# A change to a kernel

A Trainium2 kernel in Tile. Each change is traced through the code before it is run; then its result is given, and at the end why.

## The inputs

From the reference program:

~~~python
D_MODEL = 1024
BATCH = 1
SEQ = 512
DEPTH = 2
HEAD_DIM = 64
N_MEM = 256
MEM_HEADS = 4
CROSS_WIDTH = MEM_HEADS * HEAD_DIM
MIX_WIDTH = 12 * HEAD_DIM
ATTN_WIDTH = MIX_WIDTH + CROSS_WIDTH
EPS = 1e-6
NEG = -1e30
MLA_HEADS = 12
MLA_Q_RANK = 384
MLA_KV_RANK = 256
MLA_NOPE = 64
MLA_ROPE = 32
MLA_V = 64
MLA_QK = MLA_NOPE + MLA_ROPE
ROPE_THETA = 10000.0
Q_BLOCK = 128
MLA_IN = MLA_Q_RANK + MLA_KV_RANK + MLA_ROPE + CROSS_WIDTH
SWA_Q_HEADS = 12
SWA_KV_HEADS = 4
SWA_GROUP = SWA_Q_HEADS // SWA_KV_HEADS
WINDOW = 128
SWA_IN = (SWA_Q_HEADS + 2 * SWA_KV_HEADS) * HEAD_DIM + CROSS_WIDTH
D_FF = 4 * D_MODEL
N_MLA_LAYERS = (DEPTH + 1) // 2
N_SWA_LAYERS = DEPTH // 2
DEPTH_2 = 1
CONV_WIDTH_A = D_MODEL // 2
CONV_K = 3
N_HEADS = 8
N_KV_GROUPS = 2
HEADS_PER_GROUP = N_HEADS // N_KV_GROUPS
ATTN_WIDTH_2 = N_HEADS * HEAD_DIM
KV_WIDTH = N_KV_GROUPS * HEAD_DIM
CMP_BLOCK = 32
CMP_STRIDE = 16
SEL_BLOCK = 64
N_SEL = 16
WINDOW_2 = 512
N_NSA_BRANCH = 3
D_FF_2 = 2816
def setup_inputs(seed=0):
    out = dict(first_inputs(seed))
    for name, value in second_inputs(seed + 1).items():
        if name != "x":
            out[name + "_2"] = value
    return out
def setup_inputs(seed=0):
    import zlib
    import numpy as np
    out = dict(_drawn_inputs(seed))
    spreads = {}
    factors = {'attn_norm_g': 5.722,
     'mem_norm_g': 8.0,
     'mla_q_norm_g': 8.0,
     'mla_kv_norm_g': 8.0,
     'swa_sinks': 21.64,
     'norm1_g_2': 3.039,
     'q_norm_g_2': 31.841,
     'k_norm_g_2': 32.543,
     'cmp_k_pe_2': 23.021,
     'cmp_v_pe_2': 31.632,
     'norm2_g_2': 14.154,
     'ffn_conv_b_2': 20.921}
    for name, (base, spread) in spreads.items():
        noise = np.random.default_rng([zlib.crc32(name.encode()), seed]).standard_normal(out[name].shape)
        drawn = base * np.exp(spread * noise) if base else spread * noise
        out[name] = __import__('jax').numpy.asarray(drawn.astype(out[name].dtype))
    for name, factor in factors.items():
        out[name] = (out[name] * factor).astype(out[name].dtype)
    return out
~~~

## The kernel

This version passes the check below. Parts that the changes do not touch are left out, as marked.

~~~python
import heapq
import math
from contextlib import ExitStack, contextmanager
import numpy as np
import concourse.bass as bass
import concourse.tile as tile
from concourse import mybir
from concourse._compat import with_exitstack
FT = mybir.dt.float32
FR = mybir.dt.float32r
I32 = mybir.dt.int32
AF = mybir.ActivationFunctionType
OP = mybir.AluOpType
P = 128
S = 512
KD = 8
NMEM = 256
EPS = 1e-6
BIG = -1e30
CHUNK = 512
# ... lines 21 to 29 stand in the diff
MLP_ORDER = [("up", 0), ("up", 1), ("dn", 0), ("up", 2), ("dn", 1), ("up", 3), ("dn", 2), ("dn", 3)]
FFN_BLOCKS = [(0, 8), (8, 16), (16, 22)]
FFN_ORDER = [("up", 0), ("up", 1), ("dn", 0), ("up", 2), ("dn", 1), ("dn", 2)]
# ... lines 33 to 53 stand in the diff
        add(f"uq_r{g}", 3, 128, lambda a, g=g: uq(a)[:, 4 * g:4 * g + 4, 64:].reshape(384, 128))
        add(f"ukv_v{g}", 2, 256, lambda a, g=g: ukv(a)[:, 4 * g:4 * g + 4, 64:].reshape(256, 256))
        for p in (2 * g, 2 * g + 1):
            add(f"uq_n{p}", 3, 128, lambda a, p=p: uq(a)[:, 2 * p:2 * p + 2, :64].reshape(384, 128))
            add(f"ukv_k{p}", 2, 128, lambda a, p=p: ukv(a)[:, 2 * p:2 * p + 2, :64].reshape(256, 128))
    def tail(i):
        for m in range(KD):
            add(f"wo{i}_{m}", KD, 128, cols("w_o", i, m * 128, m * 128 + 128))
        for kind, b in MLP_ORDER:
            for m in range(8):
                if kind == "up":
                    t = b * 8 + m
                    add(f"up{i}_{t}", KD, 128, cols("mlp_w_up", i, t * 128, t * 128 + 128))
                else:
                    add(f"dn{i}_{b}_{m}", 8, 128,
                        lambda a, b=b, m=m: a["mlp_w_down"][i][b * 1024:b * 1024 + 1024, m * 128:m * 128 + 128])
    tail(0)
    for m in range(2):
        add(f"swa_k{m}", KD, 128, cols("swa_w_in", 0, 768 + m * 128, 896 + m * 128))
    add("swa_v", KD, 256, cols("swa_w_in", 0, 1024, 1280))
    for m in range(2):
        add(f"swa_x{m}", KD, 128, cols("swa_w_in", 0, 1280 + m * 128, 1408 + m * 128))
    for m in range(6):
        add(f"swa_q{m}", KD, 128, cols("swa_w_in", 0, m * 128, m * 128 + 128))
    tail(1)
    for key, c0 in (("kc", 2048), ("vc", 2176), ("ksl", 2304), ("kwn", 2560)):
        add(f"n_{key}", KD, 128, cols("w_in_2", 0, c0, c0 + 128))
# ... lines 81 to 84 left out
    for m in range(4):
        add(f"n_q{m}", KD, 128, cols("w_in_2", 0, 1536 + m * 128, 1664 + m * 128))
    for m in range(4):
        for key, c0 in (("ac", 512), ("ax", 1024), ("ab", 0)):
            add(f"n_{key}{m}", KD, 128, cols("w_in_2", 0, c0 + m * 128, c0 + m * 128 + 128))
    for m in range(KD):
        for j in range(2):
            c0 = 2840 + 1024 * j + 128 * m
            add(f"n_g{j}_{m}", KD, 128, cols("w_in_2", 0, c0, c0 + 128))
            add(f"n_o{j}_{m}", 4, 128, cols(("w_a_out_2", "w_b_out_2")[j], 0, m * 128, m * 128 + 128))
    for m in range(KD):
        add(f"n_wo{m}", KD, 128, cols("w_o_2", 0, m * 128, m * 128 + 128))
    for kind, b in FFN_ORDER:
        t0, t1 = FFN_BLOCKS[b]
        if kind == "up":
            for t in range(t0, t1):
                for j in range(2):
                    c0 = 2816 * j + 128 * t
                    add(f"f_u{j}_{t}", KD, 128, cols("w_ffn_in_2", 0, c0, c0 + 128))
        else:
            for m in range(KD):
                add(f"f_d{b}_{m}", t1 - t0, 128,
                    lambda a, t0=t0, t1=t1, m=m: a["w_ffn_out_2"][0][t0 * 128:t1 * 128, m * 128:m * 128 + 128])
    return plan
def _weight_layout():
# ... lines 110 to 124 stand in the diff
def pack_weights(a):
# ... lines 126 to 136 stand in the diff
       ("conv_a_w_2", 12), ("ffn_conv_w_2", 66), ("ffn_conv_b_2", 22)]
VOFF = {}
_n = 0
for _k, _c in VEC:
    VOFF[_k] = _n
    _n += _c
# ... lines 143 to 146 left out
def pack_vec(a):
    parts = []
    for name, n in VEC:
        parts.append(np.asarray(a[name], np.float32).reshape(n, P).T)
    parts.append(np.broadcast_to(a["swa_sinks"].reshape(1, 12), (P, 12)))
    g = a["q_norm_g_2"].reshape(64, 1)
    parts.append(np.concatenate([g, g], axis=0))
    for b in (1, 2):
        g = a["k_norm_g_2"][0, b].reshape(64, 1)
        parts.append(np.concatenate([g, g], axis=0))
# ... lines 157 to 196 left out
class View:
    def __init__(self, tile, ids, dtype, ops):
        self.tile, self.ids, self.dtype, self.ops = tile, ids, dtype, ops
        self.shape = ids.shape
# ... lines 201 to 204 left out
    def bitcast(self, dtype):
        return self._next(self.ids, lambda r: r.bitcast(dtype), dtype)
# ... lines 207 to 222 left out
class LazyTile:
    def __init__(self, pool, shape, dtype, name, tag, bufs, whole):
        self.pool, self.shape, self.dtype, self.name, self.tag, self.bufs = pool, shape, dtype, name, tag, bufs
        self.whole = whole
        self.n = int(np.prod(shape[1:]))
        self.t = None
        self.writes, self.reads = [], []
        self.first = self.last = None
        self.slot, self.slot_time = None, 0.0
# ... lines 232 to 245 left out
class Slots:
    def __init__(self, pool):
        self.pool, self.slots = pool, {}
# ... lines 249 to 281 left out
class Recorder:
    def __init__(self, trace, name):
        self.trace, self.name = trace, name
# ... lines 285 to 288 left out
class Trace:
    def __init__(self, nc):
        self.real_nc = nc
        self.ops = []
        self.bias = 0
        for name in ENGINES:
            setattr(self, name, Recorder(self, name))
    @contextmanager
    def later(self, n):
        self.bias += n
        yield
        self.bias -= n
    def add(self, name, method, args, kw):
        o = Op()
        o.bias = self.bias
        o.i, o.eng, o.method, o.args, o.kw = len(self.ops), name, method, args, kw
        writes = [args[0]] + ([kw["accum_out"]] if "accum_out" in kw else [])
        reads = [v for v in args[1:] if isinstance(v, View)]
        reads += [v for k, v in kw.items() if k != "accum_out" and isinstance(v, View)]
        writes = [v for v in writes if isinstance(v, View)]
        if method == "matmul" and not kw.get("start"):
            reads = reads + [args[0]]
        o.reads, o.writes = reads, writes
        eng = ENGINES[name]
        preds = set()
        def hit(x, y):
            return x[0] < y[1] and y[0] < x[1] and x[2] < y[3] and y[2] < x[3]
        for vs, is_w in ((reads, False), (writes, True)):
            for v in vs:
                t, b = v.tile, v.box()
                if t.first is None:
                    t.first = o.i
                t.last = o.i
                for j, c in t.writes:
                    if j != o.i and hit(b, c):
                        preds.add(j)
                if is_w:
                    for j, c in t.reads:
                        if j != o.i and hit(b, c):
                            preds.add(j)
        for v in reads:
            v.tile.reads.append((o.i, v.box()))
        for v in writes:
            t, b = v.tile, v.box()
            t.writes = [w for w in t.writes if not (b[0] <= w[1][0] and b[1] >= w[1][1] and b[2] <= w[1][2] and b[3] >= w[1][3])]
            t.reads = [w for w in t.reads if w[0] == o.i or not (b[0] <= w[1][0] and b[1] >= w[1][1] and b[2] <= w[1][2] and b[3] >= w[1][3])]
            t.writes.append((o.i, b))
        o.preds = preds
        out_costs = writes if writes else [v for v in reads]
        o.cost = _op_cost(eng, method, args, kw, reads, out_costs)
        o.eng = eng
        self.ops.append(o)
# ... lines 341 to 348 left out
    def schedule(self):
        ops = self.ops
# ... lines 351 to 368 left out
        for key, ts in tiles.items():
# ... lines 370 to 378 left out
        cur = 0
# ... lines 380 to 417 left out
        self.finish = 0.0
        cand = {e: None for e in engt}
        while len(order) < n:
            for e in engt:
                cand[e] = pick(e)
            st, i, e = min((c[0], c[1], e) for e, c in cand.items() if c is not None)
            heapq.heappop(ready[e] or future[e])
            o = ops[i]
            for t in o.tiles:
                if t.slot is None:
                    t.slot = heapq.heappop(free[t.key])[1]
                    if t.first > cur:
                        load[t.key][cur:t.first] += 1
# ... lines 431 to 433 left out
            order.append(i)
            done[i] = True
            while cur < n and done[cur]:
                cur += 1
# ... lines 438 to 444 left out
            for t in o.tiles:
                t.left -= 1
                t.slot_time = max(t.slot_time, vis)
                if t.left == 0:
                    heapq.heappush(free[t.key], (t.slot_time, t.slot))
                    if t.last >= cur:
                        load[t.key][cur:t.last + 1] -= 1
            for k, q in parked.items():
                while q and blocked(ops[q[0]]) is None:
                    offer(ops[heapq.heappop(q)])
            self.finish = max(self.finish, o.end)
        return order
    def set_priority(self):
# ... lines 458 to 464 stand in the diff
        self.l = [None] * len(src)
        self.acc = None
# ... lines 467 to 480 stand in the diff
        self.finish()
    def finish(self):
        self.RT = self.net.rstd_cols(self.acc, self.d, self.name)
        self.R = self.net.bcast_rows(self.RT, self.n, self.name)
class Boundary:
    def __init__(self, net):
        nc = net.nc
        self.net = net
        self.gf = net.gains("final_norm_g", 0, KD)
        self.gg = net.sm("gg", 8)
        nc.vector.tensor_tensor(self.gg, net.vec("final_norm_g", 0, KD), net.vec("norm1_g_2", 0, KD), op=OP.mult)
        self.h, self.l = [None] * KD, [None] * KD
        self.acc = [None, None]
    def tile(self, m):
        net, nc = self.net, self.net.nc
        x = net.X[m]
        self.h[m], self.l[m] = net.split_scaled(x, self.gg[:, m:m + 1], "bs")
        for j in range(2):
            kw = {"scale": self.gf[m]} if j else {}
            if self.acc[j] is None:
                self.acc[j] = net.pg("bacc")
                nc.scalar.activation(self.acc[j], x, AF.Square, **kw)
            else:
                q = net.pg("bq")
                nc.scalar.activation(q, x, AF.Square, **kw)
                nc.gpsimd.tensor_tensor(self.acc[j], self.acc[j], q, op=OP.add)
    def finish(self):
        net, nc = self.net, self.net.nc
        rf = net.rstd_cols(self.acc[0], 1024, "bf")
        p = net.ps("t")
        for b in range(4):
            net.mm(p[:, b:b + 1], self.acc[1][:, b * P:(b + 1) * P], net.ones[:, 0:1], True, True)
        v = net.sm("bv")
        nc.vector.tensor_tensor(v, p[:, :4], rf, op=OP.mult)
        nc.vector.tensor_tensor(v, v, rf, op=OP.mult)
        nc.vector.tensor_scalar(v, v, 1.0 / 1024, EPS, op0=OP.mult, op1=OP.add)
        r1 = net.rsqrt(v, "br")
        self.RT = net.keep("bRT", [P, 4])
        nc.vector.tensor_tensor(self.RT, r1, rf, op=OP.mult)
        self.Rf = net.bcast_rows(rf, S, "bf")
        self.R = net.bcast_rows(self.RT, S, "bt")
    def residual(self):
        net = self.net
        for m in range(KD):
            net.nc.vector.scalar_tensor_tensor(net.X[m], net.X[m], self.gf[m], self.Rf, op0=OP.mult, op1=OP.mult)
class Net:
    def __init__(self, ctx, tc, aps):
        self.tc, self.a = tc, aps
        self.nc = Trace(tc.nc)
        self.plan, self.blocks, self.chunks, _, self.keyk = _weight_layout()
        self.cpool = Slots(ctx.enter_context(tc.tile_pool(name="cst", bufs=1)))
        self.wpool = Slots(ctx.enter_context(tc.tile_pool(name="wts", bufs=1)))
        self.pages = Slots(ctx.enter_context(tc.tile_pool(name="pages", bufs=1)))
        self.small = Slots(ctx.enter_context(tc.tile_pool(name="small", bufs=1)))
        self.psum = Slots(ctx.enter_context(tc.tile_pool(name="psum", bufs=1, space=bass.MemoryType.PSUM)))
# ... lines 536 to 544 stand in the diff
    def keep(self, name, shape, dt=FT):
        return LazyTile(self.cpool, tuple(shape), dt, self.nm(name), None, 1, False).view()
    def pg(self, name, dt=FT, n=512):
        tag, bufs = ("pgr", NFR) if dt == FR else ("pgf", NFT)
        return LazyTile(self.pages, (P, n), dt, self.nm(name), tag, bufs, False).view()
    def sm(self, name, n=4, dt=FT):
        return LazyTile(self.small, (P, n), dt, self.nm(name), f"sm{n}", 24 if n <= 8 else 3, False).view()
    def ps(self, tag):
        return LazyTile(self.psum, (P, 512), FT, self.nm("ps" + tag), "ps" + tag, PSB[tag], True).view()
    def wtile(self, name, tag, bufs, dt):
        return LazyTile(self.wpool, (P, CHUNK), dt, name, tag, bufs, False).view()
    def load_chunk(self, i):
        nc = self.nc
        off, n = self.chunks[i]
        w = self.a["w"]
        raw = self.wtile(f"wr{i}", "raw", RAWBUFS, FT)
        nc.sync.dma_start(raw[:, :n], bass.AP(tensor=w.tensor, offset=w.offset + off, ap=[[n, P], [1, n]]))
        h = self.wtile(f"wh{i}", "h", WBUFS, FR)
        l = self.wtile(f"wl{i}", "l", WBUFS, FR)
        nc.scalar.copy(h[:, :n], raw[:, :n])
        eng = nc.gpsimd if self.pool_chunk(i) else nc.vector
        eng.tensor_tensor(l[:, :n], raw[:, :n], h[:, :n].bitcast(FT), op=OP.subtract)
        self.wtiles[i] = (h, l)
    def pool_chunk(self, i):
        return self.first_key[i].startswith(POOL_KEYS)
    def W(self, key, k):
        ch, off, c = self.blocks[key, k]
        if ch not in self.wtiles:
            self.load_chunk(ch)
        h, l = self.wtiles[ch]
# ... lines 575 to 585 stand in the diff
    def split(self, src, name):
        nc = self.nc
        n = src.shape[-1]
        h = self.pg(name + "h", FR)[:, :n]
        l = self.pg(name + "l", FR)[:, :n]
        nc.scalar.copy(h, src)
        nc.vector.tensor_tensor(l, src, h.bitcast(FT), op=OP.subtract)
        return h, l
    def vec(self, name, i=0, n=1):
        o = VOFF[name] + i
        return self.vecs[:, o:o + n]
    def gains(self, name, i0, n):
        return [self.vec(name, i0 + j) for j in range(n)]
# ... lines 599 to 613 stand in the diff
        nb = acc.shape[-1] // P
        p = self.ps("t")
        for b in range(nb):
            self.mm(p[:, b:b + 1], acc[:, b * P:(b + 1) * P], self.ones[:, 0:1], True, True)
        v = self.sm(name + "v", nb)
        nc.vector.tensor_scalar(v, p[:, :nb], 1.0 / d, EPS, op0=OP.mult, op1=OP.add)
        return self.rsqrt(v, name)
    def bcast_rows(self, rt, n, name):
        nc = self.nc
        dg = self.pg(name + "dg")
        for b in range(n // P):
            nc.vector.tensor_scalar(dg[:, b * P:(b + 1) * P], self.ident, rt[:, b:b + 1], None, op0=OP.mult)
        p = self.ps("t")
        self.mm(p[:, :n], self.ones, dg[:, :n], True, True)
# ... lines 628 to 641 stand in the diff
                    self.mm(o, h, xh[k], k == order[0], False)
                    self.mm(o, h, xl[k], False, False)
                    self.mm(o, l, xh[k], False, k == order[-1])
            for (key, m, ev), p in zip(grp, pss):
                ev(p)
    def dense_tm(self, key, c, xh, xl, nt, ev):
        kk = self.keyk[key]
        for t in range(nt):
            p = self.ps("d")
            o = p[:, :c]
            ts = slice(t * P, t * P + P)
            for k in range(kk):
                h, l = self.W(key, k)
                self.mm(o, xh[k][:, ts], h, k == 0, False)
                self.mm(o, xh[k][:, ts], l, False, False)
                self.mm(o, xl[k][:, ts], h, False, k == kk - 1)
            ev(t, p)
    def setup(self):
        nc = self.nc
        self.vecs = self.keep("vecs", [P, NV])
        self.cst = self.keep("cstt", [P, NCST])
# ... lines 663 to 686 stand in the diff
        with nc.later(600):
            nc.sync.dma_start(self.posr, bass.AP(tensor=pr.tensor, offset=pr.offset, ap=[[0, P], [1, S]]))
            nc.sync.dma_start(self.posc, self.a["posc"])
    def swap_rows(self, u, n):
        r = self.pg("swap")
        for a in range(0, P, n):
            b = a ^ n
            self.nc.sync.dma_start(r[a:a + n], u[b:b + n])
        return r
    def rope_tables(self, posr, icol, scol, name):
        nc = self.nc
        v = nc.vector
        ang = self.pg(name + "ang")
        k = self.pg(name + "k")
        v.tensor_copy(ang, posr)
        v.tensor_scalar(ang, ang, icol, None, op0=OP.mult)
        magic = 12582912.0
        v.tensor_scalar(k, ang, 1.0 / (2.0 * math.pi), magic, op0=OP.mult, op1=OP.add)
        v.tensor_scalar(k, k, magic, None, op0=OP.subtract)
        c1 = 6.28125
        c2 = float(np.float32(np.floor((2 * math.pi - c1) * 2.0 ** 22) / 2.0 ** 22))
        c3 = float(np.float32(2 * math.pi - c1 - c2))
        for c in (c1, c2, c3):
            v.scalar_tensor_tensor(ang, k, -c, ang, op0=OP.mult, op1=OP.add)
        lim = 3.1415925
        v.tensor_scalar(ang, ang, -lim, lim, op0=OP.max, op1=OP.min)
        sin = self.pg(name + "sin")
        cos = self.pg(name + "cos")
        nc.scalar.activation(sin, ang, AF.Sin)
        nc.scalar.activation(cos, ang, AF.Sin, scale=0.5)
        v.tensor_tensor(cos, cos, cos, op=OP.mult)
# ... lines 718 to 727 stand in the diff
            vf = self.pg(f"memv{i}")
            def kev(m):
# ... lines 730 to 736 stand in the diff
    def qstack(self, src, name):
        nc = self.nc
        out = []
        for j in range(2):
            a, b = slice(64 * j, 64 * j + 64), slice(64 - 64 * j, 128 - 64 * j)
            q = self.pg(name, FR)
            nc.scalar.copy(q[a], src[a])
            nc.vector.tensor_tensor(q[b], src[a], q[a].bitcast(FT), op=OP.subtract)
            out.append(q)
        return out
    def kstack(self, src, k1, k2):
        nc = self.nc
        for j in range(2):
            a, b = slice(64 * j, 64 * j + 64), slice(64 - 64 * j, 128 - 64 * j)
            nc.scalar.copy(k1[j][a], src[a])
            nc.scalar.copy(k1[j][b], src[a])
            nc.vector.tensor_tensor(k2[j][a], src[a], k1[j][a].bitcast(FT), op=OP.subtract)
            nc.vector.tensor_tensor(k2[j][b], src[a], k1[j][a].bitcast(FT), op=OP.subtract)
    def soft(self, p, n, mask, sc, init, nm, sm, dst):
        nc = self.nc
        nc.vector.tensor_tensor_reduce(dst, p, mask, scale=-sc, scalar=init, op0=OP.add, op1=OP.min,
                                       accum_out=nm)
        nc.scalar.activation(dst, dst, AF.Exp, bias=nm, scale=-1.0, accum_out=sm)
    def pt_bank(self, pieces):
        nc = self.nc
        t = self.ps("t")
# ... lines 763 to 766 left out
        h = self.pg("pth", FR)
        l = self.pg("ptl", FR)
# ... lines 769 to 776 left out
    def vsplit(self, p, nh, rt, name):
        nc = self.nc
        v = self.pg(name, FR).split(P)
        ps = p[:, :nh * 64].split(64)
# ... lines 781 to 796 left out
    def cross_scores(self, q, kk):
        nc = self.nc
        nm, sm = self.sm("nm"), self.sm("sum")
        pp = [self.pg("cp") for _ in range(2)]
        dst = [pp[t // 2][:, (t % 2) * 256:(t % 2) * 256 + 256] for t in range(4)]
        for t in range(4):
            p = self.ps("s")
            self.mm(p[:, :256], q[:, t * P:t * P + P], kk[:, :256], True, False)
            self.mm(p[:, :256], q[:, t * P:t * P + P], kk[:, 256:], False, True)
            self.soft(p[:, :256], 256, self.cmask[:, :256], 0.125, 3e38, nm[:, t:t + 1], sm[:, t:t + 1], dst[t])
        self.normalize(dst, sm)
        return dst
    def normalize(self, dst, sm):
        nc = self.nc
        r = self.sm("rinv")
        nc.vector.reciprocal(r, sm)
        for t in range(4):
            nc.gpsimd.tensor_scalar(dst[t], dst[t], r[:, t:t + 1], 1.0, op0=OP.mult, op1=OP.mult)
    def cross_pv(self, h, dst, vv, out):
        o = self.ps("o")
# ... lines 817 to 821 left out
    def cross(self, i, qs, os_set):
# ... lines 823 to 825 left out
        for h in range(5):
            cur = (h, self.cross_scores(qs[h], kk[h])) if h < 4 else None
            if prev is not None:
# ... lines 829 to 833 left out
            prev = cur
    def mla(self, nx, osh, osl):
        nc = self.nc
        c = [None] * 5
        def cev(m):
            def f(p):
# ... lines 840 to 848 stand in the diff
                nn.tile(m, split=False)
            nn.finish()
            for m in range(len(cc)):
                nc.vector.tensor_tensor(cc[m], cc[m], nn.R, op=OP.mult)
# ... lines 853 to 858 stand in the diff
            u = self.pg("kru")
            nc.vector.tensor_tensor(u[:64], p[:64], nx.R[:64], op=OP.mult)
            t = self.pg("krt")
# ... lines 862 to 873 stand in the diff
        sc = 96.0 ** -0.5
        ropes, vvs, Q, K = {}, {}, {}, {}
        def proj_group(g):
            def rev(p):
                u = self.pg("qr")
                nc.scalar.copy(u, p)
                r = self.ps("t"); self.mm(r, self.perm32, u, True, True)
                w = self.pg("qrw")
                nc.vector.tensor_tensor(w, r, sin, op=OP.mult)
                nc.gpsimd.tensor_tensor(u, u, cos, op=OP.mult)
                nc.vector.tensor_tensor(u, u, w, op=OP.add)
                ropes[g] = u
            self.dense([(f"uq_r{g}", P, rev)], ch[:3], cl[:3])
            vvs[g] = []
            def vev(t, p):
                vvs[g].append(self.vsplit(p, 4, None, "mv"))
            self.dense_tm(f"ukv_v{g}", 256, ch[3:], cl[3:], 4, vev)
        def proj_pair(p):
            def qev(ps):
                for j in range(2):
                    h = 2 * p + j
                    Q[h] = self.pg("Q")
                    nc.scalar.copy(Q[h][0:64], ps[64 * j:64 * j + 64])
                    r = 32 * (h % 4)
                    nc.vector.tensor_copy(Q[h][64:96], ropes[h // 4][r:r + 32])
            def kev(ps):
                for j in range(2):
                    h = 2 * p + j
                    K[h] = self.pg("K")
                    nc.scalar.copy(K[h][0:64], ps[64 * j:64 * j + 64])
                    nc.gpsimd.tensor_scalar(K[h][64:96], kr[64:96], 1.0, 1.0, op0=OP.mult, op1=OP.mult)
            self.dense([(f"uq_n{p}", P, qev)], ch[:3], cl[:3])
            self.dense([(f"ukv_k{p}", P, kev)], ch[3:], cl[3:])
        def scores(h):
            nm, sm = self.sm("nm"), self.sm("sum")
            pa, pb, pc = self.pg("pa"), self.pg("pb"), self.pg("pc")
            dst = [pb[:, 384:512], pc[:, :256], pb[:, :384], pa]
            for t in range(4):
                n = (t + 1) * P
                p = self.ps("s")
                self.mm(p[:, :n], Q[h][:96, t * P:t * P + P], K[h][:96, :n], True, True)
                self.soft(p[:, :n], n, self.cmask[:, 384 - t * P:512], sc, 3e38, nm[:, t:t + 1], sm[:, t:t + 1], dst[t])
            self.normalize(dst, sm)
# ... lines 917 to 939 left out
    def swa(self, nx, osh, osl):
        nc = self.nc
        kk = []
        def kev(p):
            u = self.pg("sk")
            nc.vector.tensor_tensor(u, p, nx.R, op=OP.mult)
            k1 = [self.pg("kk1", FR) for _ in range(2)]
            k2 = [self.pg("kk2", FR) for _ in range(2)]
            self.kstack(u, k1, k2)
            kk.extend(zip(k1, k2))
# ... lines 950 to 952 left out
        qs = []
        def xev(p):
            u = self.pg("qx")
            nc.vector.tensor_tensor(u, p, nx.R, op=OP.mult)
            qs.extend(self.qstack(u, "qxs"))
# ... lines 958 to 991 left out
        def scores(h):
# ... lines 993 to 998 left out
            nm, sm = self.sm("nm"), self.sm("sum")
# ... lines 1000 to 1033 left out
    def wo(self, i, osh, osl, nxt):
        nc = self.nc
        def ev(m):
            def f(p):
                nc.vector.tensor_tensor(self.X[m], p, self.X[m], op=OP.add)
                nxt.tile(m)
            return f
        self.dense([(f"wo{i}_{m}", P, ev(m)) for m in range(KD)], osh, osl, il=3,
                   ks=[6, 7, 0, 1, 2, 3, 4, 5])
        nxt.finish()
    def mlp(self, i, nx, after):
        nc = self.nc
        H = {}
        def up_ev(b, m):
            def f(p):
                a = self.pg("ma")
                nc.vector.scalar_tensor_tensor(a, p, 0.0, nx.R, op0=OP.max, op1=OP.mult)
# ... lines 1051 to 1053 left out
        def dn_ev(b, m):
            def f(p):
                nc.vector.tensor_tensor(self.X[m], p, self.X[m], op=OP.add)
# ... lines 1057 to 1060 left out
        for kind, b in MLP_ORDER:
            if kind == "up":
                H[b] = ([None] * 8, [None] * 8)
                self.dense([(f"up{i}_{b * 8 + m}", P, up_ev(b, m)) for m in range(8)], nx.h, nx.l, il=3 if first else 1)
                first = False
            else:
                self.dense([(f"dn{i}_{b}_{m}", P, dn_ev(b, m)) for m in range(8)], H[b][0], H[b][1])
                del H[b]
# ... lines 1069 to 1076 stand in the diff
            self.wo(i, osh, osl, n2)
            if stop == f"wo{i}":
                return
            nx = Norm(self, self.X, self.gains("attn_norm_g", 8, KD), 1024, "n1")
            if i == 0:
                self.mlp(i, n2, nx.tile)
                nx.finish()
            elif stop == "mlp1":
                self.mlp(i, n2, lambda m: None)
            else:
                b = Boundary(self)
                self.mlp(i, n2, b.tile)
                b.finish()
# ... lines 1090 to 1092 left out
    def second_block(self, nx, stop):
        nc = self.nc
        v = nc.vector
        aux = [self.pg("aux") for _ in range(5)]
# ... lines 1097 to 1104 left out
        sel = self.keep("sel", [4, 256])
        nc.sync.dma_start(sel, self.a["sel"])
        posr = self.pg("posr2", I32)
        pr = self.a["posr2"]
        nc.sync.dma_start(posr, bass.AP(tensor=pr.tensor, offset=pr.offset, ap=[[0, P], [1, S]]))
        cos, sin = self.rope_tables(posr, self.cst[:, 642:643], self.cst[:, 643:644], "r64")
        blk2 = self.cst[:, 644:646]
        KS = {}
        def csev(n):
            def f(p):
                KS[n] = self.pg("ks").split(256)
# ... lines 1116 to 1121 left out
        v.tensor_tensor(rt2, nx.RT, nx.RT, op=OP.mult)
# ... lines 1123 to 1131 left out
        def kev(j):
            def f(p):
                u = self.pg("ku")
                nc.scalar.activation(u, p, AF.Copy, scale=self.vec("k_norm_g_2", j))
                sumsq(p, ssk_v, j)
                kraw.append(u)
            return f
# ... lines 1139 to 1176 left out
        v.tensor_scalar(hrt, nx.RT, 0.5, None, op0=OP.mult)
# ... lines 1178 to 1205 left out
        for n in ("k", "v"):
# ... lines 1207 to 1218 left out
            hp = self.pg("hp")
# ... lines 1220 to 1278 left out
        def a_path(m):
            st = {}
            def cev(p):
                st["c"] = self.pg("ac")
                v.tensor_tensor(st["c"], p, nx.R, op=OP.mult)
            def xev(p):
                t = self.pg("at")
                v.tensor_tensor(t, p, st["c"], op=OP.mult)
                nc.gpsimd.tensor_tensor(t, t, nx.R, op=OP.mult)
                st["y"] = self.conv(t, [self.vec("conv_a_w_2", k * 4 + m) for k in range(3)], None)
# ... lines 1289 to 1297 left out
        def scores(h, br):
            k1, k2 = kk[br, h // 4]
            nm, nm2, sm = self.sm("nm"), self.sm("nm2"), self.sm("sum")
# ... lines 1301 to 1335 left out
        for h in range(9):
            cur = [scores(h, 0), scores(h, 1)] if h < 8 else None
# ... lines 1338 to 1349 left out
        for m in range(KD):
            tt = [None, None]
            pr = [None, None]
# ... lines 1353 to 1388 left out
    def ffn(self, nx):
# ... lines 1390 to 1393 left out
        for kind, b in FFN_ORDER:
            t0, t1 = FFN_BLOCKS[b]
            if kind == "up":
                H[b] = ([None] * (t1 - t0), [None] * (t1 - t0))
                st = {}
                def gev(t):
                    def f(p):
                        g = self.pg("fg")
                        v.tensor_tensor(g, p, nx.R, op=OP.mult)
# ... lines 1403 to 1409 left out
                def uev(t, b=b, t0=t0):
                    def f(p):
                        u = self.pg("fu")
                        v.tensor_tensor(u, p, nx.R, op=OP.mult)
# ... lines 1414 to 1416 left out
                jobs = []
                for t in range(t0, t1):
                    jobs += [(f"f_u0_{t}", P, gev(t)), (f"f_u1_{t}", P, uev(t))]
                self.dense(jobs, nx.h, nx.l, il=3 if first else 1)
                first = False
            else:
                def dev(m, b=b):
                    def f(p):
                        v.scalar_tensor_tensor(self.X[m], p, 0.5, self.X[m], op0=OP.mult, op1=OP.add)
                        if b == 2:
                            nc.sync.dma_start(self.a["out"][:, m, :], self.X[m])
                    return f
                self.dense([(f"f_d{b}_{m}", P, dev(m)) for m in range(KD)], H[b][0], H[b][1])
                del H[b]
    def store(self):
        for m in range(KD):
            self.nc.sync.dma_start(self.a["out"][:, m, :], self.X[m])
@with_exitstack
# ... lines 1435 to 1441 stand in the diff
    else:
        net.second_block(nx, stop)
    net.nc.emit(tc, net.nc.schedule())
def pack(inputs):
    a = {k: np.asarray(v) for k, v in inputs.items()}
    x = a["x"][0]
    mem = a["mem"][0]
    return {
        "w": pack_weights(a),
        "vec": pack_vec(a),
        "cst": pack_const(),
        "xT": np.ascontiguousarray(x.T.reshape(KD, P, S).transpose(1, 0, 2)),
        "memT": np.ascontiguousarray(mem.T.reshape(KD, P, NMEM).transpose(1, 0, 2)),
        "posr": np.ascontiguousarray(a["positions"]),
# ... lines 1456 to 1458 left out
        "posc": np.ascontiguousarray(a["positions"].reshape(4, P).T),
    }
def kernel(**inputs):
# ... lines 1462 to 1466 left out
    for name, v in arrays.items():
        aps[name] = nc.dram_tensor(name, v.shape, mybir.dt.from_np(v.dtype), kind="ExternalInput").ap()
    aps["out"] = nc.dram_tensor("out", (P, KD, S), FT, kind="ExternalOutput").ap()
# ... lines 1470 to 1473 left out
    return np.ascontiguousarray(out.transpose(1, 0, 2).reshape(KD * P, S).T)[None]
~~~

## The check

Each version is built for the chip and then run in the instruction-level simulator with its race detector on. The run must end, and the outputs must be finite and agree with the reference within bounds. A version can fail by a data race, a semaphore race, a deadlock, NaN or inf, wrong values, a read of memory that it has not written, or a refusal by the build. The simulator fills memory that was never written with NaN and refuses most reads of bytes that still belong to an earlier tile. Tile gives a tile its slot at its first write; tiles of one tag take their slots in the order in which the code first writes them, while other ready work may be reordered; a deadlock over slots is found when the kernel is built.

## Change 1, to the kernel above

~~~diff
--- before.py
+++ after.py
@@ -21,9 +21,7 @@
 WBUFS = 8
 RAWBUFS = 4
 CST_AT = 60
-X_AT = 200
-POOL_KEYS = ("swa_q", "n_a", "uq", "ukv", "mla_")
-MEM_AT = 0
+POOL_KEYS = ("swa_q", "n_a", "uq", "ukv")
 NFR = 50
 NFT = 20
 PSB = {"d": 3, "s": 2, "t": 2, "o": 1}
@@ -33,21 +31,21 @@
 def _weight_plan():
     plan = []
     def add(key, k, c, fn):
-        plan.append((key, k, c, fn))
+        plan.extend((key, j, c, fn) for j in range(k))
+    def weave(keys, k, c):
+        plan.extend((key, j, c, fn) for j in range(k) for key, fn in keys)
     def cols(name, layer, c0, c1):
         return lambda a: a[name][layer][:, c0:c1]
-    for i in range(2):
-        for m in range(2):
-            add(f"memk{i}_{m}", KD, 128, cols("w_mem_kv", i, m * 128, m * 128 + 128))
-        add(f"memv{i}", KD, 256, cols("w_mem_kv", i, 256, 512))
-    for m in range(5):
-        add(f"mla_c{m}", KD, 128, cols("mla_w_in", 0, m * 128, m * 128 + 128))
+    weave([(f"mla_c{m}", cols("mla_w_in", 0, m * 128, m * 128 + 128)) for m in range(5)], KD, 128)
     def kr(a):
         w = a["mla_w_in"][0][:, 640:672]
         return np.concatenate([w, w[:, 16:], w[:, :16]], axis=1)
-    add("mla_kr", KD, 64, kr)
     for m in range(2):
         add(f"mla_x{m}", KD, 128, cols("mla_w_in", 0, 672 + m * 128, 800 + m * 128))
+    add("mla_kr", KD, 64, kr)
+    for i in range(2):
+        weave([(f"memk{i}_{m}", cols("w_mem_kv", i, m * 128, m * 128 + 128)) for m in range(2)], KD, 128)
+        add(f"memv{i}", KD, 256, cols("w_mem_kv", i, 256, 512))
     uq = lambda a: a["mla_w_uq"][0].reshape(384, 12, 96)
     ukv = lambda a: a["mla_w_ukv"][0].reshape(256, 12, 128)
     for g in range(3):
@@ -110,15 +108,14 @@
     plan = _weight_plan()
     blocks, chunks, off, cur = {}, [], 0, 0
     keyk = {}
-    for key, k, c, _ in plan:
-        keyk[key] = k
-        for j in range(k):
-            if cur + c > CHUNK:
-                chunks.append((off, cur))
-                off += P * cur
-                cur = 0
-            blocks[key, j] = (len(chunks), cur, c)
-            cur += c
+    for key, j, c, _ in plan:
+        keyk[key] = j + 1
+        if cur + c > CHUNK:
+            chunks.append((off, cur))
+            off += P * cur
+            cur = 0
+        blocks[key, j] = (len(chunks), cur, c)
+        cur += c
     chunks.append((off, cur))
     off += P * cur
     return plan, blocks, chunks, off, keyk
@@ -126,11 +123,12 @@
     plan, blocks, chunks, total, _ = _weight_layout()
     w = np.empty(total, np.float32)
     views = [w[o:o + P * n].reshape(P, n) for o, n in chunks]
-    for key, k, c, fn in plan:
-        m = fn(a)
-        for j in range(k):
-            ch, co, _ = blocks[key, j]
-            views[ch][:, co:co + c] = m[j * P:(j + 1) * P]
+    mats = {}
+    for key, j, c, fn in plan:
+        if key not in mats:
+            mats[key] = fn(a)
+        ch, co, _ = blocks[key, j]
+        views[ch][:, co:co + c] = mats[key][j * P:(j + 1) * P]
     return w
 VEC = [("attn_norm_g", 16), ("mlp_norm_g", 16), ("mem_norm_g", 8), ("final_norm_g", 8),
        ("mla_q_norm_g", 3), ("mla_kv_norm_g", 2), ("norm1_g_2", 8), ("norm2_g_2", 8),
@@ -458,7 +456,8 @@
         for o in self.ops:
             o.prio = -(o.i + o.bias)
 class Norm:
-    def __init__(self, net, src, gains, d, name):
+    def __init__(self, net, src, gains, d, name, into=None, adder="gpsimd"):
+        self.into, self.adder = into, getattr(net.nc, adder)
         self.net, self.src, self.gains, self.d, self.name = net, src, gains, d, name
         self.n = src[0].shape[-1]
         self.h = [None] * len(src)
@@ -467,14 +466,15 @@
     def tile(self, m, split=True):
         net, nc = self.net, self.net.nc
         if split:
-            self.h[m], self.l[m] = net.split_scaled(self.src[m], self.gains[m], f"{self.name}s{m}")
+            self.h[m], self.l[m] = net.split_scaled(self.src[m], self.gains[m], f"{self.name}s{m}",
+                                                    self.into and self.into[m])
         if self.acc is None:
             self.acc = net.pg(f"{self.name}acc")[:, :self.n]
             nc.scalar.activation(self.acc, self.src[m], AF.Square)
         else:
             q = net.pg(f"{self.name}q{m}")[:, :self.n]
             nc.scalar.activation(q, self.src[m], AF.Square)
-            nc.gpsimd.tensor_tensor(self.acc, self.acc, q, op=OP.add)
+            self.adder.tensor_tensor(self.acc, self.acc, q, op=OP.add)
     def all(self):
         for m in range(len(self.src)):
             self.tile(m)
@@ -536,9 +536,8 @@
         self.uid = 0
         self.wtiles = {}
         self.first_key = {}
-        for key, k, _, _ in self.plan:
-            for j in range(k):
-                self.first_key.setdefault(self.blocks[key, j][0], key)
+        for key, j, _, _ in self.plan:
+            self.first_key.setdefault(self.blocks[key, j][0], key)
     def nm(self, s):
         self.uid += 1
         return f"{s}_{self.uid}"
@@ -575,11 +574,10 @@
         return h[:, off:off + c], l[:, off:off + c]
     def mm(self, out, lhsT, rhs, start, stop):
         self.nc.tensor.matmul(out, lhsT, rhs, start=start, stop=stop)
-    def split_scaled(self, src, g, name):
+    def split_scaled(self, src, g, name, into=None):
         nc = self.nc
         n = src.shape[-1]
-        h = self.pg(name + "h", FR)[:, :n]
-        l = self.pg(name + "l", FR)[:, :n]
+        h, l = into or (self.pg(name + "h", FR)[:, :n], self.pg(name + "l", FR)[:, :n])
         nc.scalar.activation(h, src, AF.Copy, scale=g)
         nc.vector.scalar_tensor_tensor(l, src, g, h.bitcast(FT), op0=OP.mult, op1=OP.subtract)
         return h, l
@@ -599,15 +597,8 @@
     def rsqrt(self, v, name):
         nc = self.nc
         n = v.shape[-1]
-        t = self.sm(name + "t", n)
         y = self.sm(name + "y", n)
-        nc.vector.tensor_scalar(t.bitcast(I32), v.bitcast(I32), 1, None, op0=OP.logical_shift_right)
-        nc.vector.tensor_scalar(y.bitcast(I32), t.bitcast(I32), -1, 0x5F3759DF, op0=OP.mult, op1=OP.add)
-        for i in range(3):
-            nc.vector.tensor_tensor(t, y, y, op=OP.mult)
-            nc.vector.tensor_tensor(t, t, v, op=OP.mult)
-            nc.vector.tensor_scalar(t, t, -0.5, 1.5, op0=OP.mult, op1=OP.add)
-            nc.vector.tensor_tensor(y, y, t, op=OP.mult)
+        nc.gpsimd.tensor_scalar(y, v, -0.5, 1.0, op0=OP.pow, op1=OP.mult)
         return y
     def rstd_cols(self, acc, d, name):
         nc = self.nc
@@ -628,14 +619,16 @@
         r = self.pg(name + "R")[:, :n]
         nc.scalar.copy(r, p[:, :n])
         return r
-    def dense(self, jobs, xh, xl, il=1, n=S, ks=None):
+    def dense(self, jobs, xh, xl, il=1, n=S, ks=None, banks="ddd", before=None):
         i = 0
         while i < len(jobs):
             grp = jobs[i:i + (il if i == 0 else 1)]
             i += len(grp)
-            pss = [self.ps("d") for _ in grp]
+            pss = [self.ps(b) for b in banks[:len(grp)]]
             order = ks or list(range(self.keyk[grp[0][0]]))
             for k in order:
+                if before is not None:
+                    before(k)
                 for (key, m, ev), p in zip(grp, pss):
                     h, l = self.W(key, k)
                     o = p[:m, :n]
@@ -663,24 +656,17 @@
         self.ones = self.keep("ones", [P, P])
         nc.vector.memset(self.ones, 1.0)
         nc.scalar.activation(self.sm("warm", 1), self.ones[:, :1], AF.Exp)
-        mem = [self.pg(f"mem{j}") for j in range(4)]
+        self.X = [self.keep(f"x{m}", [P, S]) for m in range(KD)]
+        nc.sync.dma_start(self.X[0], self.a["xT"][:, 0, :])
         nc.sync.dma_start(self.vecs, self.a["vec"])
-        for j in range(4):
-            with nc.later(MEM_AT * j):
-                nc.sync.dma_start(mem[j], self.a["memT"][:, 2 * j:2 * j + 2, :].rearrange("p a b -> p (a b)"))
         with nc.later(CST_AT):
             nc.sync.dma_start(self.cst, self.a["cst"])
-        self.X = [self.keep(f"x{m}", [P, S]) for m in range(KD)]
-        for m in range(KD):
-            with nc.later(X_AT):
-                nc.sync.dma_start(self.X[m], self.a["xT"][:, m, :])
         self.ident = self.cst[:, 0:128]
         self.perm32 = self.cst[:, 128:256]
         self.cmask = self.keep("cmask", [P, 512])
         nc.gpsimd.memset(self.cmask[:, :384], 0.0)
         nc.gpsimd.tensor_scalar(self.cmask[:, 384:], self.cst[:, 256:384], 1.0, 1.0, op0=OP.mult, op1=OP.mult)
         self.swamask = self.cst[:, 384:640]
-        self.memsrc = [mem[k // 2][:, (k % 2) * 256:(k % 2) * 256 + 256] for k in range(KD)]
         self.posr = self.pg("posr", I32)
         self.posc = self.keep("posc", [P, 4], I32)
         pr = self.a["posr"]
@@ -718,10 +704,21 @@
         v.tensor_scalar(cos, cos, -2.0, 1.0, op0=OP.mult, op1=OP.add)
         v.tensor_scalar(sin, sin, scol, None, op0=OP.mult)
         return cos, sin
-    def mem_phase(self):
-        nc = self.nc
-        nm = Norm(self, self.memsrc, self.gains("mem_norm_g", 0, KD), 1024, "mem")
+    def mem_prep(self):
+        nc = self.nc
+        raw = [self.pg(f"mem{j}") for j in range(4)]
+        hp = [self.pg(f"memh{j}", FR) for j in range(4)]
+        lp = [self.pg(f"meml{j}", FR) for j in range(4)]
+        half = lambda t, k: t[k // 2][:, (k % 2) * 256:(k % 2) * 256 + 256]
+        for j in range(4):
+            nc.sync.dma_start(raw[j], self.a["memT"][:, 2 * j:2 * j + 2, :].rearrange("p a b -> p (a b)"))
+        src = [half(raw, k) for k in range(KD)]
+        nm = Norm(self, src, self.gains("mem_norm_g", 0, KD), 1024, "mem",
+                  [(half(hp, k), half(lp, k)) for k in range(KD)])
         nm.all()
+        return nm
+    def mem_phase(self, nm):
+        nc = self.nc
         self.memk, self.memv = [], []
         for i in range(2):
             kf = self.pg(f"memk{i}")
@@ -730,7 +727,7 @@
                 return lambda p: nc.vector.tensor_tensor(kf[:, m * 256:m * 256 + 256], p[:, :NMEM], nm.R, op=OP.mult)
             def vev(t, p):
                 nc.scalar.activation(vf[:, t * 256:t * 256 + 256], p[:, :256], AF.Copy, scale=nm.RT[:, t:t + 1])
-            self.dense([(f"memk{i}_{m}", P, kev(m)) for m in range(2)], nm.h, nm.l, il=2 if i == 0 else 1, n=NMEM)
+            self.dense([(f"memk{i}_{m}", P, kev(m)) for m in range(2)], nm.h, nm.l, il=2, n=NMEM)
             self.dense_tm(f"memv{i}", 256, nm.h, nm.l, 2, vev)
             self.memk.append(kf)
             self.memv.append(vf)
@@ -840,9 +837,16 @@
                 c[m] = self.pg(f"cqkv{m}")
                 nc.vector.tensor_tensor(c[m], p, nx.R, op=OP.mult)
             return f
-        self.dense([(f"mla_c{m}", P, cev(m)) for m in range(5)], nx.h, nx.l, il=3)
-        nq = Norm(self, c[:3], self.gains("mla_q_norm_g", 0, 3), 384, "nq")
-        nkv = Norm(self, c[3:], self.gains("mla_kv_norm_g", 0, 2), 256, "nkv")
+        def before(k):
+            for j in ((0,), (1, 2), (3, 4), (5, 6), (7,), (), (), ())[k]:
+                if j:
+                    nc.sync.dma_start(self.X[j], self.a["xT"][:, j, :])
+                nx.tile(j)
+                if j == KD - 1:
+                    nx.finish()
+        self.dense([(f"mla_c{m}", P, cev(m)) for m in range(5)], nx.h, nx.l, il=5, banks="dddss", before=before)
+        nq = Norm(self, c[:3], self.gains("mla_q_norm_g", 0, 3), 384, "nq", adder="vector")
+        nkv = Norm(self, c[3:], self.gains("mla_kv_norm_g", 0, 2), 256, "nkv", adder="vector")
         ch, cl = [], []
         for nn, cc, g in ((nq, c[:3], nq.gains), (nkv, c[3:], nkv.gains)):
             for m in range(len(cc)):
@@ -853,6 +857,13 @@
                 h, l = self.split_scaled(cc[m], g[m], "cn")
                 ch.append(h)
                 cl.append(l)
+        qs = []
+        def xev(p):
+            u = self.pg("qx")
+            nc.vector.tensor_tensor(u, p, nx.R, op=OP.mult)
+            qs.extend(self.qstack(u, "qxs"))
+        nm = self.mem_prep()
+        self.dense([("mla_x0", P, xev), ("mla_x1", P, xev)], nx.h, nx.l)
         cos, sin = self.rope_tables(self.posr, self.cst[:, 640:641], self.cst[:, 641:642], "r32")
         kr = self.pg("kr")
         def krev(p):
@@ -862,12 +873,8 @@
             nc.vector.tensor_tensor(kr[:32], u[:32], cos[:32], op=OP.mult)
             nc.vector.tensor_tensor(t[:32], u[32:64], sin[32:64], op=OP.mult)
             nc.vector.tensor_tensor(kr[64:96], kr[:32], t[:32], op=OP.add)
-        qs = []
-        def xev(p):
-            u = self.pg("qx")
-            nc.vector.tensor_tensor(u, p, nx.R, op=OP.mult)
-            qs.extend(self.qstack(u, "qxs"))
-        self.dense([("mla_kr", 64, krev), ("mla_x0", P, xev), ("mla_x1", P, xev)], nx.h, nx.l)
+        self.dense([("mla_kr", 64, krev)], nx.h, nx.l)
+        self.mem_phase(nm)
         def os_set(k, src):
             osh[k], osl[k] = self.split(src, "os")
         self.cross(0, qs, os_set)
@@ -1069,8 +1076,7 @@
     def first_block(self, stop):
         for i in range(2):
             if i == 0:
-                nx = Norm(self, self.X, self.gains("attn_norm_g", 0, KD), 1024, "n0")
-                nx.all()
+                nx = Norm(self, self.X, self.gains("attn_norm_g", 0, KD), 1024, "n0", adder="vector")
             osh, osl = [None] * KD, [None] * KD
             (self.mla if i == 0 else self.swa)(nx, osh, osl)
             n2 = Norm(self, self.X, self.gains("mlp_norm_g", 8 * i, KD), 1024, f"m{i}")
@@ -1435,7 +1441,6 @@
 def build(ctx: ExitStack, tc: tile.TileContext, aps, stop=None):
     net = Net(ctx, tc, aps)
     net.setup()
-    net.mem_phase()
     nx = net.first_block(stop)
     if nx is None:
         net.store()
~~~

### Trace

**Step 1. Hunks in order.**
1. Constants: `X_AT` and `MEM_AT` go, and `POOL_KEYS` loses `"mla_"`.
2. `_weight_plan`: entries become one per (key, j). `weave` interleaves keys under each j. The order becomes mla_c, mla_x, mla_kr, memk/memv.
3. `_weight_layout`, `pack_weights` and `first_key` walk the flat plan.
4. `Norm`: gains `into` and `adder`, and `split_scaled` takes `into`.
5. `rsqrt`: ten vector operations become one `gpsimd` pow, and tile t disappears.
6. `dense`: gains `banks` and `before`.
7. `setup`: mem loads go, and only X[0] is loaded there.
8. `mem_phase` is split into `mem_prep` and `mem_phase(nm)`; il is 2 for both layers.
9. `mla`: `before` loads X and runs the norm. Five groups run on "dddss". The x projection moves ahead of kr, and mem is computed inside.
10. `first_block` loses `nx.all()`, and `build` loses `net.mem_phase()`.

**Step 2. Does the flat plan keep host packing and device lookup in agreement?**
`plan.extend(...)` consumes its generator at once, so `key`, `c` and `fn` are bound correctly. For mla_c the order is (c0,0),(c1,0),(c2,0),(c3,0), which is chunk 0 with 4*128 = 512 columns. Then come (c4,0),(c0,1),(c1,1),(c2,1) as chunk 1. Forty blocks make 10 full chunks.

mla_x0 and mla_x1 take 2 chunks each, and mla_kr takes 8*64 = 512, one chunk. Each memk pair is 16 blocks, 4 chunks, and each memv is 8*256, 4 chunks.

`keyk[key] = j + 1` ends at 8 for j = 7, since j rises for every key. `pack_weights` writes `mats[key][j * P:(j + 1) * P]` at `blocks[key, j]`, the same table that `W` reads. Layout and lookup agree, interleaving included.

**Step 3. Does weight consumption fit `WBUFS = 8`?**
In the first group, k = 0 asks for c0..c4 at j = 0 (chunks 0 and 1), k = 1 asks for c0..c4 at j = 1 (chunks 1 and 2), and k = 7 ends in chunk 9. That is plan order, with at most two or three chunks alive.

With il=2, memk asks both keys under each k, again plan order. memv holds 4 chunks over t = 0 and 1. The traced order c, x, kr, mem0, mem1 is the plan's, and the maximum stays below 8.

**Step 4. Is every X tile, and every h/l, written before it is read?**
`before(k)` runs ahead of the matmuls of k.
- k=0: j=0, `if j:` false, so no load; X[0] came from `nc.sync.dma_start(self.X[0], ...)` in `setup`.
- k=1: j=1,2, loaded then tiled. k=2: 3,4. k=3: 5,6.
- k=4: j=7, then `nx.finish()`. k=5..7: the empty tuple.

The matmul at k reads `xh[k]`, and `xh` is the list `nx.h` itself, which `tile` fills in place. At k=4, h[4] was made at k=2; at k=7, h[7] at k=4. The gains read `vecs`, whose DMA is traced in `setup`. All eight X tiles are loaded before `wo` adds into them.

`nx.R` is first read by `cev` through `ev(p)`, after the whole k loop, so `finish` at k=4 precedes it. Its `bcast_rows` reads `self.ident`, loaded with `cst` in `setup`.

**Step 5. Do the five open accumulators collide or run out of banks?**
`banks[:5]` gives d,d,d,s,s against `PSB` d=3 and s=2, exactly filling both tags. `finish` in the middle needs only "t", which has 2. All eight banks are separate tiles, so each start flag clears only its own bank; the Trainium skill's PSUM page confines that clearing to the bank and written quadrants.

The default "ddd" serves the il=2 and il=3 callers and single groups. After the group, `ev` drains each bank. The "s" banks are next asked for by `cross_scores`, long after. No cycle is visible.

**Step 6. Do page slots suffice in traced order?**
"pgr" has 50. At mla_kr: nx h/l 16, ch/cl 10, mem h/l 8, qs 4, making 38. At mem_phase nx is already dead.

"pgf" has 20:
- After `cev`: posr, n0R and five c, 7; the nq norm adds acc and q, 9.
- `mem_prep`: posr, n0R, four raw, acc and q, 8.
- Rope: posr, n0R, memR, ang, k, sin and cos, 7.
- `mem_phase`: posr, cos, sin, kr, memR and four memk/memv pages, at most 9.

All stay well under. The small tags lose a tile per rsqrt.

**Step 7. Is `into` handled correctly?**
`self.into and self.into[m]` yields None or a pair (h, l); `into or (...)` then skips `self.pg` for a pair. `half(hp, k)` is a 256-column view, equal to `src.shape[-1]`. Halves of a page are disjoint columns, and the recorder's box test separates them. `raw` is filled by four DMAs, j covering k = 2j and 2j+1, before `nm.all()`. `all` ends in `self.finish()`, so `nm.R` and `nm.RT` exist for `mem_phase`.

**Step 8. Is the new pow legal and right?**
`nc.gpsimd.tensor_scalar(y, v, -0.5, 1.0, op0=OP.pow, op1=OP.mult)` gives v^-0.5 * 1. In `rstd_cols` and `Boundary.finish`, v is an `sm` tile in SBUF, so the rule against GpSimd touching PSUM (the Trainium skill's PSUM page) is kept there. v is a mean square plus EPS, hence positive, and pow yields no NaN. Three Newton steps approximated the same value.

Other callers of `rsqrt` may stand in lines left out; their operand memory is not shown. Whether the builder accepts pow on this engine is not stated by the Trainium skill, and this remains the open risk.

**Step 9. Adders, names and moved code.**
`getattr(net.nc, adder)` finds the recorder set for "vector"; the add has SBUF fp32 operands starting at one partition. `memsrc` has no printed reader left. `nm` in `mla` is read by `mem_phase(nm)`, while `scores` binds its own local. `mem_phase` precedes `self.cross(0, ...)`, so memk and memv exist for both layers. `xev` appends x0 then x1 as before, using `nx.R`, already made. Dependences follow `Trace.add`, which compares boxes for the moved operations too.

**Step 10. Weighing.**
No printed line leads to a failure. The riskiest new accesses are the X tiles and h/l made while the first group accumulates; `before(k)` ahead of the matmuls, with its table (0),(1,2),(3,4),(5,6),(7), closes that. The remaining doubt is pow on GpSimd and unseen callers, a possible refusal by the build. The forecast is a pass.

Verdict before the run: it passes the check (chance of passing: 86 in 100).

### Result

The version was refused by the build.

~~~text
AssertionError: tensor_scalar on nc.gpsimd: op0=pow and op1=mult must each be one of bypass, add, subtract, mult, max, min, is_equal, is_gt, is_ge, is_le, is_lt, the Pool engine's TENSOR_SCALAR op set (neuron-cc: NCC_IXCG966 "Instruction engine check failed (Pool)"; a bit-vector op pair is a Vector-engine-only form there, NCC_IBIR766). not_equal and the bit-vector ops run on nc.vector.tensor_scalar; divide, pow, mod and abs_max on neither engine's tensor_scalar
  line 1476, in kernel: build(tc, aps)
  line 1449, in build: net.nc.emit(tc, net.nc.schedule())
  line 346, in emit: getattr(getattr(nc, names[o.eng]), o.method)(*[r(x) for x in o.args], **{k: r(v) for k, v in o.kw.items()})
~~~

## Trying a fix

Step 8 left this risk open. The message refuses `op0=pow` in a `tensor_scalar` on `nc.gpsimd`; `op1=mult` is in the allowed set. The only printed pow is `nc.gpsimd.tensor_scalar(y, v, -0.5, 1.0, op0=OP.pow, op1=OP.mult)` in `rsqrt`, which the change set in place of the Newton sequence. The refusal comes in `emit`, line 346, after `net.nc.schedule()` had returned. Naming `nc.vector` would not help: the message bars pow on both engines' `tensor_scalar`. A repair has to supply v^-0.5 from accepted operations. The sequence taken out does so and held in the passing kernel; its shift and integer seed belong on the vector engine. Mending `rsqrt` serves every caller, and the rest of the change stays.

~~~diff
--- before.py
+++ after.py
@@ -599,5 +599,12 @@
         n = v.shape[-1]
         y = self.sm(name + "y", n)
-        nc.gpsimd.tensor_scalar(y, v, -0.5, 1.0, op0=OP.pow, op1=OP.mult)
+        t = self.sm(name + "t", n)
+        nc.vector.tensor_scalar(t.bitcast(I32), v.bitcast(I32), 1, None, op0=OP.logical_shift_right)
+        nc.vector.tensor_scalar(y.bitcast(I32), t.bitcast(I32), -1, 0x5F3759DF, op0=OP.mult, op1=OP.add)
+        for i in range(3):
+            nc.vector.tensor_tensor(t, y, y, op=OP.mult)
+            nc.vector.tensor_tensor(t, t, v, op=OP.mult)
+            nc.vector.tensor_scalar(t, t, -0.5, 1.5, op0=OP.mult, op1=OP.add)
+            nc.vector.tensor_tensor(y, y, t, op=OP.mult)
         return y
     def rstd_cols(self, acc, d, name):
~~~

No pow remains in the printed code, and the restored operations, dtypes and engine are those of the passing version, so this refusal goes. Each call takes one more small tile, t, as before the change; tags of width up to 8 have 24 slots. The schedule is new for the moved X loads, the five accumulators and the memory phase, so a fault after the refused instruction could still show. Steps 2 to 7 support those parts, which leaves a modest doubt. Chance of passing: 88 in 100.

The patched version passed the check.

The run confirms that the patched version builds and passes the check; it was not run on a chip. The patch cures the fault and gives up only the single Pool instruction: `rsqrt` returns to `nc.vector`, and the rest of the change stays. The try's "integer seed belong on the vector engine" is too broad: the message bars only the shift from Pool, since `mult` and `add` are in its set.

## Why change 1 failed

The deciding rule comes from the builder's message: a `tensor_scalar` takes only operations of its engine's set, and pow is in neither engine's. Before the change, `rsqrt` reached the inverse root with a logical shift, mult and add on `nc.vector`, so it emitted no pow. Every printed norm reaches `rsqrt`, through `rstd_cols` or `Boundary.finish`, so no order of the operations avoids the rule.

On a chip. The build refuses this version, so no program exists and nothing reaches a chip.

The trace in hindsight. Step 8 failed. It asked whether pow is legal, but settled only that `v` is in SBUF and positive, then left acceptance by the engine as "the open risk", and Step 10 still forecast a pass. Step 10's "No printed line leads to a failure" is false, since the pow line stands in the diff. The printed code gave a warning: every other printed `gpsimd.tensor_scalar` uses only mult, and the removed code spent a shift and Newton rounds on a plain inverse root.

Step 8 also pointed at callers in lines left out, though the printed callers already settle the case.

Step 1 miscounts: the removed `rsqrt` issued two vector operations and then four in each of three rounds, which is fourteen and not "ten". The ten full mla_c chunks of Step 2 and the 9 pages of Step 6 at the nq norm recount correctly. The patched version's pass bears out that the moved loads, the five accumulators and the moved memory phase hid no second fault that the check finds.

To carry over. When a change gives a `tensor_scalar` a new operation, or moves one to another engine, treat the operation's membership in that engine's set as unproven unless a printed use on that engine, a page or a message supports it, and weigh the forecast accordingly.
